# A change to a kernel

A Trainium2 kernel in Tile. Each change is traced through the code before it is run; then its result is given, and at the end why.

## The inputs

From the reference program:

~~~python
D_MODEL = 1024
BATCH = 1
SEQ = 1024
DEPTH = 1
GRID_W = 64
CTX_LEN = 256
D_BRANCH = D_MODEL // 2
NA_HEAD_DIM = 64
NA_HEADS = D_BRANCH // NA_HEAD_DIM
WIN_ROWS = 8
WIN_COLS = 16
Q_COLS = 16
BAND_COLS = min(Q_COLS + WIN_COLS, GRID_W)
SHORT_CONV_W = 3
CONF_CONV_W = 31
N_BRANCH = 3
EPS = 1e-6
NEG_INF = -1e30
A_Q = 0 * D_BRANCH
A_K = 1 * D_BRANCH
A_V = 2 * D_BRANCH
A_Z = 3 * D_BRANCH
B_B = 4 * D_BRANCH
B_C = 5 * D_BRANCH
B_V = 6 * D_BRANCH
B_Z = 7 * D_BRANCH
C_GLU = 8 * D_BRANCH
C_Z = 10 * D_BRANCH
GATES = 11 * D_BRANCH
D_IN = GATES + N_BRANCH * D_MODEL
kernel_name = 'hybrid_na_shortconv_conformer_dit'
_drawn_inputs = setup_inputs
def setup_inputs(seed: int = 0) -> dict:
    key = jax.random.key(seed)
    ks = jax.random.split(key, 20)
    def nrm(k, shape, scale):
        return jax.random.normal(k, shape, jnp.float32) * scale
    return {
        'x': nrm(ks[0], (BATCH, SEQ, D_MODEL), 1.0),
        'c': nrm(ks[1], (BATCH, D_MODEL), 1.0),
        'ctx': nrm(ks[2], (BATCH, CTX_LEN, D_MODEL), 1.0),
        'c_ctx': nrm(ks[3], (D_MODEL,), 1.0),
        'norm_g': 1.0 + nrm(ks[4], (DEPTH, D_MODEL), 0.05),
        'w_ada': nrm(ks[5], (DEPTH, D_MODEL, 3 * D_MODEL), D_MODEL ** -0.5),
        'b_ada': nrm(ks[6], (DEPTH, 3 * D_MODEL), 0.02),
        'w_in': nrm(ks[7], (DEPTH, D_MODEL, D_IN), D_MODEL ** -0.5),
        'q_norm_g': 1.0 + nrm(ks[8], (DEPTH, NA_HEAD_DIM), 0.05),
        'k_norm_g': 1.0 + nrm(ks[9], (DEPTH, NA_HEAD_DIM), 0.05),
        'rpb': nrm(ks[10], (DEPTH, NA_HEADS, 2 * WIN_ROWS - 1, 2 * WIN_COLS - 1), 0.1),
        'conv_short_w': nrm(ks[11], (DEPTH, SHORT_CONV_W, D_BRANCH), SHORT_CONV_W ** -0.5),
        'conv_conf_w': nrm(ks[12], (DEPTH, CONF_CONV_W, D_BRANCH), CONF_CONV_W ** -0.5),
        'conv_conf_b': nrm(ks[13], (DEPTH, D_BRANCH), 0.02),
        'ln_conf_g': 1.0 + nrm(ks[14], (DEPTH, D_BRANCH), 0.05),
        'ln_conf_b': nrm(ks[15], (DEPTH, D_BRANCH), 0.02),
        'w_out_a': nrm(ks[16], (DEPTH, D_BRANCH, D_MODEL), D_BRANCH ** -0.5),
        'w_out_b': nrm(ks[17], (DEPTH, D_BRANCH, D_MODEL), D_BRANCH ** -0.5),
        'w_out_c': nrm(ks[18], (DEPTH, D_BRANCH, D_MODEL), D_BRANCH ** -0.5),
        'w_o': nrm(ks[19], (DEPTH, D_MODEL, D_MODEL), D_MODEL ** -0.5),
    }
def setup_inputs(seed=0):
    import zlib
    import numpy as np
    out = dict(_drawn_inputs(seed))
    spreads = {}
    factors = {'ctx': 3.369,
     'q_norm_g': 8.0,
     'k_norm_g': 8.0,
     'rpb': 49.503,
     'conv_conf_b': 8.0,
     'ln_conf_g': 7.172,
     'ln_conf_b': 27.228}
    for name, (base, spread) in spreads.items():
        noise = np.random.default_rng([zlib.crc32(name.encode()), seed]).standard_normal(out[name].shape)
        drawn = base * np.exp(spread * noise) if base else spread * noise
        out[name] = __import__('jax').numpy.asarray(drawn.astype(out[name].dtype))
    for name, factor in factors.items():
        out[name] = (out[name] * factor).astype(out[name].dtype)
    return out
~~~

## The kernel

This version passes the check below. Parts that the changes do not touch are left out, as marked.

~~~python
from contextlib import ExitStack
import concourse.bass as bass
import concourse.tile as tile
from concourse import mybir
from concourse._compat import with_exitstack
from concourse.masks import make_identity
F32 = mybir.dt.float32
F32R = mybir.dt.float32r
BF16 = mybir.dt.bfloat16
AF = mybir.ActivationFunctionType
ALU = mybir.AluOpType
AX = mybir.AxisListType
PSUM = bass.MemoryType.PSUM
DRAM = bass.MemoryType.DRAM
P = 128
D = 1024
KT = 8
S = 1024
L = 256
EPS = 1e-6
HD = 64
IMG_W = 48
TYPE_OFF = (0, 288, 672)
MASK_N = 960
MASK_PAD = 1024
WARM = 10
NT = 2
ROWS = 14
LAG = 3
EARLY = 6
RAW1 = 6
CTX_AT = (8, 3, 3, 3)
LO_POOL, LO_POOL2, W_POOL = (7,), (4, 5, 6, 7), (0, 1, 2, 4, 5, 6)
CTX_ROWS = {0: 1, 1: 2, 2: 3, 3: 4, 4: 5, 5: 6, 6: 7, 7: 7}
@with_exitstack
def tile_hybrid(ctx: ExitStack, tc, x, xT, cx, cond, crow, ng, w_ada, b_ada, wqkv, wz,
# ... lines 37 to 39 left out
    cst = ctx.enter_context(tc.tile_pool(name="cst", bufs=1))
    hctx = ExitStack()
    hp_pool = hctx.enter_context(tc.tile_pool(name="hT", bufs=1))
    edge = ctx.enter_context(tc.tile_pool(name="edge", bufs=1, side="right"))
    edge.tile([P, 32], F32, name="edge")
    rp = ctx.enter_context(tc.tile_pool(name="rp", bufs=6, side="right"))
    wctx = ExitStack()
    wp = wctx.enter_context(tc.tile_pool(name="w", bufs=9, side="right"))
    dram = ctx.enter_context(tc.tile_pool(name="dram", bufs=1, space=DRAM))
    mctx = ExitStack()
    ps_m = mctx.enter_context(tc.tile_pool(name="ps_m", bufs=2, space=PSUM))
    ps_q = mctx.enter_context(tc.tile_pool(name="ps_q", bufs=1, space=PSUM))
    cst.tile([P, 56], F32, name="pad0")
    ident = cst.tile([P, P], F32, name="ident")
    make_identity(nc, ident)
    ones = cst.tile([P, P], F32, name="ones")
    pool.memset(ones, 1.0)
    half_neg = cst.tile([P, 8], F32, name="half_neg")
    pool.memset(half_neg, -0.5)
    def const(src, shape, name):
        t = cst.tile(shape, F32, name=name)
        nc.sync.dma_start(t, src)
        return t
    def rsqrt_mean(dst, ss, n, k):
        pool.tensor_scalar(out=dst, in0=ss, scalar1=1.0 / n, scalar2=EPS, op0=ALU.mult, op1=ALU.add)
        pool.tensor_tensor(out=dst, in0=dst, in1=half_neg[:, :k], op=ALU.pow)
    def split_chunk(src, n, lo_eng, raw=None):
        wp = state["wp"]
        if raw is None:
            raw = wp.tile([P, 384], F32, tag="wr", name="wr", bufs=3)
            nc.sync.dma_start(raw[:, :n], src)
        hi = wp.tile([P, 384], F32R, tag="wh", name="wh")
        act.copy(hi[:, :n], raw[:, :n])
        lo = wp.tile([P, 384], F32R, tag="wl", name="wl")
        state["lo"] = lo_eng.tensor_tensor(out=lo[:, :n], in0=raw[:, :n], in1=hi[:, :n].bitcast(F32), op=ALU.subtract)
        return hi, lo
    def load_w(src, kts, lo_eng):
        parts = []
        for k0 in range(0, kts, 3):
            n = min(3, kts - k0)
            hi, lo = split_chunk(src[:, k0 * P : (k0 + n) * P], n * P, lo_eng)
            for i in range(n):
                parts.append((hi[:, i * P : (i + 1) * P], lo[:, i * P : (i + 1) * P]))
        return parts
    def mm3(ps, terms):
        n = len(terms)
        for i, (ah, al, bh, bl) in enumerate(terms):
            pe.matmul(ps, ah, bh, start=i == 0, stop=False)
            pe.matmul(ps, ah, bl, start=False, stop=False)
            pe.matmul(ps, al, bh, start=False, stop=i == n - 1)
    def qkv_weights(hp):
        return [split_chunk(wqkv[hp, :, k * 384 : (k + 1) * 384], 384, (dve, pool)[k % 2]) for k in range(KT)]
    vd = [dram.tile([S, P], F32, name=f"vd{i}") for i in range(4)]
    yad = [dram.tile([P, S], F32, name=f"yad{i}") for i in range(4)]
    ud = [dram.tile([P, S], F32, name=f"ud{i}") for i in range(4)]
    zad = [dram.tile([P, S], F32, name=f"zad{i}") for i in range(4)]
    zbd = [dram.tile([P, S], F32, name=f"zbd{i}") for i in range(4)]
    ysd = [[[dram.tile([P, S], F32, name=f"ysd{n}{i}{h}") for h in range(2)] for i in range(4)] for n in range(2)]
    zcd = [dram.tile([P, S], F32, name=f"zcd{i}") for i in range(4)]
    cvd = [dram.tile([P, S], F32, name=f"cvd{i}") for i in range(4)]
    gd = [dram.tile([P, S], F32, name=f"gd{i}") for i in range(3 * KT)]
    td = [[dram.tile([P, 512], F32, name=f"td{i}{j}") for j in range(4)] for i in range(4)]
    ZA, BG, CG, BV, BZ, CA, CGL, CZ, GT = 0, 4, 8, 12, 16, 20, 24, 28, 32
    B512 = [slice(0, 512), slice(512, 1024)]
    state = {"wp": wp}
    qg8 = cst.tile([P, 1], F32, name="qg8")
    kgn = cst.tile([P, 1], F32, name="kgn")
    def qkv(hp, w=None, cts=None, first=(), psc=None, mid=None):
        w = w or qkv_weights(hp)
        qT = a1.tile([P, S], F32, tag="qT", name="qT")
        kT = a1.tile([P, 8, P], F32, tag="kT", name="kT")
        kcT = a1.tile([P, L], F32, tag="kcT", name="kcT")
        tms = []
        def image(ts):
            for t in ts:
# ... lines 115 to 117 left out
                else:
                    ps = ps_m.tile([P, 512], F32, tag="m", name="ps")
                    mm3(ps[:, :384], [(hcols(0, k, sl), hcols(1, k, sl), w[k][0], w[k][1]) for k in range(KT)])
                tm = a1.tile([P, 256], F32, tag="tm", name="tm", bufs=5)
                raw = a1.tile([P, 384], F32, tag="raw", name="raw", bufs=3)
# ... lines 123 to 126 left out
                if t % 4 == 3:
                    hf = t // 4
                    ps = ps_q.tile([P, 512], F32, tag="q", name="psq")
# ... lines 130 to 133 left out
                    ps = ps_q.tile([P, 512], F32, tag="q", name="psk")
# ... lines 135 to 139 left out
        def values():
            vb = a1.tile([P, 8, P], F32, tag="vb", name="vb")
            vsrc = vd[hp].rearrange("(r j c) d -> j r c d", r=16, j=8, c=8)
            for j in range(8):
                nc.sync.dma_start(vb[:, j, :], vsrc[j])
            return vb
        def context():
            if not state["vc"]:
                a1.tile([P, 2 * L], F32R, tag="cht", name="cht", bufs=4)
            state["vc"] = 1
            vc = [a1.tile([P, 2, P], F32R, tag=f"vc{h}", name="vc") for h in range(2)]
            pc = psc or [ps_m.tile([P, 512], F32, tag="m", name="psc"), ps_q.tile([P, 512], F32, tag="q", name="psc")]
            for k in range(KT):
                if cts:
                    cht = cts[k // 2][:, k % 2]
                else:
                    cht = a1.tile([P, 2 * L], F32R, tag="cht", name="cht", bufs=4)
# ... lines 157 to 164 left out
            pst_ = ps_q.tile([P, 512], F32, tag="q", name="pskc")
            for t in range(2):
                tm = a1.tile([P, 256], F32, tag="tm", name="tmc", bufs=5)
                raw = a1.tile([P, 384], F32, tag="raw", name="rawc", bufs=3)
# ... lines 169 to 188 left out
        state[hp] = (qT, kT, kcT, vb, vc)
    def norm(ps, dst, n):
        sq = a1.tile([P, 256], F32, tag="sqh", name="sqh", bufs=1)
        act.activation(sq[:, : n * HD], ps, AF.Square)
        ss = cst.tile([P, 4], F32, tag="ssh", name="ssh", bufs=3)
        dve.tensor_reduce(out=ss[:, :n], in_=sq[:, : n * HD].rearrange("p (h d) -> p h d", d=HD), axis=AX.X, op=ALU.add)
        rsqrt_mean(ss[:, :n], ss[:, :n], HD, n)
        dve.tensor_tensor(out=dst.rearrange("p (h d) -> p h d", d=HD), in0=ps.rearrange("p (h d) -> p h d", d=HD),
                          in1=ss[:, :n].rearrange("p (h o) -> p h o", o=1).broadcast_to([P, n, HD]), op=ALU.mult)
    hlf = [[hp_pool.tile([P, 2, 512], F32R, name=f"ha{k}") for k in range(KT)]]
    def hcols(part, k, sl):
        o = sl.start // 512
        return hlf[o][k][:, part, sl.start - o * 512 : sl.stop - o * 512]
    chd = dram.tile([KT, P, 2 * L], F32, name="chd")
    def tmp(name="tmp"):
        return rp.tile([P, 512], F32, tag="tmp", name=name)
    a1ctx = ExitStack()
    a1 = a1ctx.enter_context(tc.tile_pool(name="a1", bufs=1))
    A_t = cst.tile([P, KT, 2], F32, name="A_t")
    state["vc"] = 0
    B_t = cst.tile([P, KT, 2], F32, name="B_t")
    def glu(i, load=None):
        for _ in glu_steps(i, load):
            pass
    def glu_steps(i, load=None):
# ... lines 214 to 216 left out
        for b in range(2):
            ps = ps_m.tile([P, 512], F32, tag="m", name="gps")
# ... lines 219 to 224 left out
        for b in range(2):
            ps = ps_m.tile([P, 512], F32, tag="m", name="aps")
# ... lines 227 to 229 left out
    with tc.tile_pool(name="st", bufs=1) as st, tc.tile_pool(name="ps_t", bufs=1, space=PSUM) as pst:
        zr = rp.tile([P, 512], F32R, tag="tmp", name="zr")
        dve.tensor_copy(zr, half_neg[:, 0:1].broadcast_to([P, 512]))
        warm = pst.tile([P, 512], F32, tag="t", name="warm", bufs=NT)
        for i in range(WARM):
            pe.matmul(warm, zr[:, :P], zr, start=True, stop=True)
        def row4k(name, dt=F32):
            return st.tile([P, D], dt, tag="row", name=name, bufs=ROWS)
        def four(t):
            return t.rearrange("p (a b n) -> p a b n", a=2, b=2)
        def two(t):
            return t.rearrange("p (a n) -> p a n", a=2)
        cond_t = const(cond, [P, KT, 2], "cond_t")
        sig = cst.tile([P, KT, 2], F32, name="sig")
        act.activation(sig, cond_t, AF.Sigmoid)
        dve.tensor_tensor(out=cond_t, in0=cond_t, in1=sig, op=ALU.mult)
        def silu_rows(i):
            r = row4k("sc1") if i else st.tile([P, D], F32, name="sc")
            for h in range(2):
                ps = pst.tile([P, 512], F32, tag="t", name="c_ps", bufs=NT)
                for k in range(4):
                    pe.transpose(out=ps[:, k * P : k * P + P], in_=cond_t[:, 4 * h + k, i : i + 1].broadcast_to([P, P]), identity=ident)
                if i:
                    act.copy(r[:, B512[h]], ps)
                else:
                    dve.tensor_copy(r[:, B512[h]], ps)
            return four(r)
        def load_w_ada(k):
            ws = []
            for j in (1, 0):
                w = four(hp_pool.tile([P, D], F32, tag=f"hb{7 - 2 * k - j}", name="wada") if 2 * k + j < EARLY else row4k("wada"))
                nc.sync.dma_start(w, four(w_ada[j, k]))
                ws.append(w)
            return ws
        def load_x(src, t, x_):
            nc.sync.dma_start(x_, four(src[t * P : (t + 1) * P, :]))
            return x_
        def normed(xt, eng=dve):
            sq = st.tile([P, 2, 2, 256], BF16, tag="sq", name="sq")
            ss = st.tile([P, 1], F32, tag="ss", name="ss", bufs=2)
            act.activation(sq, xt, AF.Square, accum_out=ss)
            rs = st.tile([P, 1], F32, tag="rs", name="rs", bufs=2)
            rsqrt_mean(rs, ss, D, 1)
            eng.tensor_scalar(out=xt, in0=xt, scalar1=rs, scalar2=None, op0=ALU.mult)
            return xt
        def modulated(k, tiles, i, hi, lo, on=act, sub=dve):
            n = len(tiles) * P
            pt = pst.tile([P, 512], F32, tag="t", name="xT_ps", bufs=NT)
# ... lines 278 to 281 left out
            xh = st.tile([P, 512], F32, tag="xh", name="xh", bufs=3)
# ... lines 283 to 290 left out
        b1 = cst.tile([P, KT], F32, name="b1")
        pool.tensor_scalar(out=b1, in0=b_t[:, 8:16], scalar1=1.0, scalar2=None, op0=ALU.add)
        x0 = [load_x(x, t, four(a1.tile([P, D], F32, tag=("qT", "kT", "vb")[t], name="xt")) if t < 3 else four(row4k("xt"))) for t in range(4)]
        wa = [load_w_ada(0)]
        scx = silu_rows(1)
        first = [ps_m.tile([P, 512], F32, tag="m", name="ps") for t in range(2)]
        first += [pst.tile([P, 512], F32, tag="k", name="ps", bufs=3) for t in range(3)]
        first.append(ps_q.tile([P, 512], F32, tag="q", name="ps"))
        dx = st.tile([P, KT, 2], F32, name="dx")
        w0 = []
        def image_ada(k):
            junk = st.tile([P, 2, 2, 256], BF16, tag="junk", name="junk", bufs=1)
            da = st.tile([P, 2], F32, tag="da", name="da", bufs=2)
            for j in range(2):
                dve.scalar_tensor_tensor(out=junk, in0=wa[k][j], scalar=1.0, in1=sc, op0=ALU.mult, op1=ALU.mult,
                                         accum_out=da[:, j : j + 1])
            dve.tensor_scalar(out=A_t[:, k, 0:1], in0=da[:, 0:1], scalar1=b1[:, k : k + 1], scalar2=ng_t[:, k : k + 1], op0=ALU.add, op1=ALU.mult)
            state["ada"] = dve.tensor_scalar(out=B_t[:, k, 0:1], in0=da[:, 1:2], scalar1=b_t[:, k : k + 1], scalar2=None, op0=ALU.add)
        def ctx_ada(i):
            k, j = i // 2, i % 2
            w, d = wa[k][j], dx[:, k, j : j + 1]
            if i not in CTX_ROWS:
                junk = st.tile([P, 2, 2, 256], BF16, tag="junk", name="junk", bufs=1)
                dve.scalar_tensor_tensor(out=junk, in0=w, scalar=1.0, in1=scx, op0=ALU.mult, op1=ALU.mult, accum_out=d)
            else:
                pool.tensor_tensor(out=w, in0=w, in1=scx, op=ALU.mult)
                sq = st.tile([P, 2, 2, 256], BF16, tag="sq", name="sq")
                act.activation(sq, w, AF.Identity, accum_out=d)
# ... lines 319 to 322 left out
        def outer(k, ts):
            for t in ts:
                o, sl = first[t][:, :384], slice(t * P, t * P + P)
                pe.matmul(o, hcols(0, k, sl), w0[k][0], start=k == 0, stop=False)
                pe.matmul(o, hcols(0, k, sl), w0[k][1], start=False, stop=False)
                pe.matmul(o, hcols(1, k, sl), w0[k][0], start=False, stop=k == KT - 1)
        hlf.append([])
        def second(k):
            hlf[1].append(hp_pool.tile([P, 2, 512], F32R, tag=f"hb{k}", name=f"hb{k}"))
            modulated(k, x1, 0, hcols(0, k, slice(512, 768)), hcols(1, k, slice(512, 768)), act, (dve, pool)[k in LO_POOL2])
            outer(k, (4, 5))
# ... lines 334 to 361 left out
        def rest_image():
            x1 = [normed(load_x(x, t, four(row4k("xt")))) for t in (6, 7)]
            for k in range(KT):
                modulated(k, x1, 0, hcols(0, k, slice(768, S)), hcols(1, k, slice(768, S)), (act, dve)[k % 4 > 0])
# ... lines 366 to 371 left out
        def load_rows(src):
            hi, lo = row4k("ghi", F32R), row4k("glo", F32R)
            for o in range(0, D, 384):
                sl = slice(o, min(o + 384, D))
                raw = wp.tile([P, 384], F32, tag="wr", name="wr", bufs=3)
                n = sl.stop - o
                nc.sync.dma_start(raw[:, :n], src[:, sl])
                act.copy(hi[:, sl], raw[:, :n])
                dve.tensor_tensor(out=lo[:, sl], in0=raw[:, :n], in1=hi[:, sl].bitcast(F32), op=ALU.subtract)
            return [(hi[:, k * P : k * P + P], lo[:, k * P : k * P + P]) for k in range(KT)]
        def context_h():
            for k in range(0, KT, 2):
                c = two(row4k("ch0", F32R))
                for i in range(2):
                    modulated(k + i, xc, 1, c[:, i, :L], c[:, i, L:], dve, pool)
                nc.sync.dma_start(chd[k : k + 2].rearrange("k p n -> p k n"), c.bitcast(F32))
                ch0.append(c)
        def middle():
            g = glu_steps(0, load_rows)
            for c in (0, 1, 0):
                context_h() if c else next(g, None)
# ... lines 393 to 397 left out
        qkv(0, w0, ch0, first, [pst.tile([P, 512], F32, tag="k", name="psc", bufs=3) for _ in range(2)], middle)
        w1 = [split_chunk(wqkv[1, :, k * 384 : k * 384 + 384], 384, (dve, pool)[k % 2], w1raw[k] if k < RAW1 else None)
              for k in range(KT)]
    with tc.tile_pool(name="at", bufs=1, reuse_waits="tile") as at, \
            tc.tile_pool(name="ps_s", bufs=1, space=PSUM) as ps_s, \
            tc.tile_pool(name="ps_p", bufs=2, space=PSUM) as ps_p:
        mk = []
        mka = at.tile([P, 2, MASK_PAD], BF16, name="mka")
# ... lines 406 to 414 left out
        for h in range(2):
            t = at.tile([P, S], F32R, name=f"qlz{h}")
# ... lines 417 to 419 left out
        for i in range(4):
            t = at.tile([P, 768], F32, name=f"pbuf{i}")
# ... lines 422 to 424 left out
        def stacks(hp, h):
# ... lines 426 to 428 left out
            qd = at.tile([P, S], F32R, tag=f"qd{h}", name="qd")
            ql = qlz[h]
            ks = at.tile([P, 8, P], F32R, tag=f"ks{h}", name="ks")
            kc = at.tile([P, L], F32R, tag=f"kc{h}", name="kc")
            vs = at.tile([P, 8, P], F32R, tag=f"vs{h}", name="vs")
# ... lines 434 to 443 left out
        def attend(hp):
            ya = at.tile([P, 16, 64], F32, tag="ya", name="ya", bufs=1)
            for h in range(2):
# ... lines 447 to 451 left out
                for hf in range(2):
                    v = at.tile([P, 12, IMG_W], F32, tag="vimg", name="vimg", bufs=2)
                    nc.sync.dma_start(v, rpbs[head, :, 4 - 4 * hf : 16 - 4 * hf])
                    vt.append(v)
                for cb in range(4):
# ... lines 457 to 461 left out
                    for hf in range(2):
                        bias = at.tile([P, 384], F32, tag="bias", name="bias", bufs=3)
# ... lines 464 to 467 left out
                        sl = ps_s.tile([P, 512], F32, tag="sl", name="sl")
                        sc = ps_s.tile([P, 512], F32, tag="sc", name="sc")
# ... lines 470 to 476 left out
                        mn = cst.tile([P, 4], F32, tag="mn", name="mn", bufs=4)
# ... lines 478 to 490 left out
                    py = ps_s.tile([P, 512], F32, tag="py", name="py")
                    for g in range(0, n + 2, 2):
                        m = min(2, n + 2 - g)
                        pp = ps_p.tile([P, 512], F32, tag="pp", name="pp")
# ... lines 495 to 499 left out
                        ph = at.tile([P, 512], F32R, tag="ph", name="ph", bufs=3)
                        act.copy(ph[:, : m * 256], pp[:, : m * 256])
                        plo = at.tile([P, 512], F32R, tag="plo", name="plo", bufs=3)
                        dve.tensor_tensor(out=plo[:, : m * 256], in0=pp[:, : m * 256], in1=ph[:, : m * 256].bitcast(F32), op=ALU.subtract)
                        for c in range(m):
                            a = chunks[g + c][1]
                            cs_ = slice(c * 256, c * 256 + 256)
                            pe.matmul(py[:, :256], a, ph[:, cs_], start=g + c == 0, stop=False)
                            state["py"] = pe.matmul(py[:, :256], a, plo[:, cs_], start=False, stop=g + c == n + 1)
                    yl = at.tile([P, 256], F32, tag="yl", name="yl", bufs=2)
                    act.copy(yl[hs], py[os, :256])
                    dve.tensor_tensor(out=ya[hs, :, cb * 16 : cb * 16 + 16],
                                      in0=py[hs, :256].rearrange("p (r c) -> p r c", c=16),
                                      in1=yl[hs].rearrange("p (r c) -> p r c", c=16), op=ALU.add)
            nc.sync.dma_start(yad[hp], ya.rearrange("p r c -> p (r c)"))
        def plain(ct, dst, gate=False):
            w = load_w(wz[ct], KT, pool)
            for b in range(2):
                ps = ps_m.tile([P, 512], F32, tag="m", name="zaps")
                mm3(ps, [(w[k][0], w[k][1], hcols(0, k, B512[b]), hcols(1, k, B512[b])) for k in range(KT)])
                t = tmp("flt")
                act.activation(t, ps, AF.Sigmoid)
                if not gate:
                    dve.tensor_tensor(out=t, in0=ps, in1=t, op=ALU.mult)
                nc.sync.dma_start(dst[:, B512[b]], t)
        def h_sums(j):
            def whole(o, k):
                t = tmp("hsum")
                pool.tensor_tensor(out=t, in0=hlf[o][k][:, 0].bitcast(F32), in1=hlf[o][k][:, 1].bitcast(F32), op=ALU.add)
                return t
            def less(i, a, b):
                pool.tensor_tensor(out=b, in0=a, in1=b, op=ALU.subtract)
                nc.sync.dma_start(td[i][j], b)
            t1, b12 = whole(0, j), whole(1, j)
            less(0, b12, t1)
            b22 = whole(1, 4 + j)
            less(2, b22, b12)
            less(1, b22, t1)
            b21 = whole(0, 4 + j)
            less(3, b21, t1)
        for hp in range(4):
            attend(hp)
            if hp < 3:
                qkv(hp + 1, w1 if hp == 0 else None)
            if hp < 3:
                with tc.issue_after(state["bias"].ins):
                    for j in ((0,), (1, 2), (3,))[hp]:
                        h_sums(j)
# ... lines 548 to 554 left out
    sp = sctx.enter_context(tc.tile_pool(name="sp", bufs=1, reuse_waits="tile"))
# ... lines 556 to 558 left out
    def s512(name, tag="s", bufs=5, dt=F32):
        return sp.tile([P, 512], dt, tag=tag, name=name, bufs=bufs)
    def split(hi, lo, src, eng):
        act.copy(hi, src)
        eng.tensor_tensor(out=lo, in0=src, in1=hi.bitcast(F32), op=ALU.subtract)
    def sub(eng, dst, a, b):
        eng.tensor_tensor(out=dst, in0=a, in1=b, op=ALU.subtract)
    def pair(t):
        return t[:, 0], t[:, 1]
    B11 = [pair(hlf[0][j]) for j in range(4)]
    B21 = [pair(hlf[0][4 + j]) for j in range(4)]
    B22 = [pair(hlf[1][4 + j]) for j in range(4)]
    T = [[pair(sp.tile([P, 2, 512], F32R, name=f"T{i}_{j}")) for j in range(4)] for i in (1, 2, 3)]
    T4 = [pair(hlf[1][j]) for j in range(4)]
    def load_t(blocks, i):
        for j in range(4):
            hi, lo = blocks[j]
            nc.sync.dma_start(lo.bitcast(F32), td[i][j])
            split(hi, lo, lo.bitcast(F32), dve)
    for i in (1, 0, 2):
        load_t(T[i], i)
    with tc.issue_after(state["py"].ins):
        for i in (6, 7):
            plain(GT + 2 * KT + i, gd[2 * KT + i], True)
    mctx.close()
    wctx.close()
    gctx = ExitStack()
    wq = gctx.enter_context(tc.tile_pool(name="wq", bufs=1, side="right", reuse_waits="tile"))
    ps_g = gctx.enter_context(tc.tile_pool(name="ps_g", bufs=6, space=PSUM, reuse_waits="tile"))
    ps_c = gctx.enter_context(tc.tile_pool(name="ps_c", bufs=1, space=PSUM, reuse_waits="tile"))
    def bank(name):
        return ps_g.tile([P, 512], F32, tag="g", name=name)
    def conv_steps():
        for i in range(4):
            u = sp.tile([P, 1056], F32, tag="upad", name="upad", bufs=2)
# ... lines 594 to 596 left out
            acc = [ps_c.tile([P, 512], F32, tag=f"cv{b}", name="cv") for b in range(2)]
            for j in range(31):
                for b in range(2):
                    src = u[:, j + b * 512 : j + b * 512 + 512]
                    if j == 0:
                        dve.tensor_scalar(out=acc[b], in0=src, scalar1=cf_t[:, i, 0:1], scalar2=None, op0=ALU.mult)
                    else:
                        dve.scalar_tensor_tensor(out=acc[b], in0=src, scalar=cf_t[:, i, j : j + 1], in1=acc[b], op0=ALU.mult, op1=ALU.add)
                yield
            for b in range(2):
                y = ev("cvo")
                act.activation(y, acc[b], AF.Identity, bias=cfb_t[:, i : i + 1])
                nc.sync.dma_start(cvd[i][:, B512[b]], y)
    conv = conv_steps()
    def conv_step(n):
        for _ in range(n):
            next(conv, None)
    def wsplit(src, eng):
        hi = wq.tile([P, 512], F32R, tag="wh", name="wh", bufs=8)
        lo = wq.tile([P, 512], F32R, tag="wl", name="wl", bufs=8)
        split(hi, lo, src, eng)
        return hi, lo
    def product(ps, w, blocks, first, last):
        for j in range(4):
            ks = slice(j * P, j * P + P)
            wh, wl = w[0][:, ks], w[1][:, ks]
            bh, bl = blocks[j]
            pe.matmul(ps, wh, bh, start=first and j == 0, stop=False, skip_group_check=True)
            pe.matmul(ps, wh, bl, start=False, stop=False, skip_group_check=True)
            pe.matmul(ps, wl, bh, start=False, stop=last and j == 3, skip_group_check=True)
    def add(ps, t, name):
        o = tmp(name)
        dve.tensor_tensor(out=o, in0=ps, in1=t, op=ALU.add)
        return o
    def ev(name):
        return sp.tile([P, 512], F32, tag="ev", name=name, bufs=4)
    def group(ct0, ct1, use0, use1, few=pool):
        raw = []
        for ct in (ct0, ct1):
            r = wq.tile([P, D], F32, tag="wr", name="wr", bufs=3)
            nc.sync.dma_start(r, wz[ct])
            raw += [r[:, :512], r[:, 512:]]
        a11, a12, a21, a22 = raw
        s1, s2, s3, s4 = (s512(f"s{i}") for i in (1, 2, 3, 4))
        a = bank("ga")
        product(a, wsplit(a11, pool), B11, True, True)
        p1 = ev("p1")
        act.copy(p1, a)
        pool.tensor_tensor(out=s1, in0=a21, in1=a22, op=ALU.add)
        sub(pool, s2, s1, a11)
        f = bank("gf")
        product(f, wsplit(s2, pool), T[1], True, True)
        u2 = ev("u2")
        dve.tensor_tensor(out=u2, in0=f, in1=p1, op=ALU.add)
        yield
        c = bank("gc")
        product(c, wsplit(s1, pool), T[0], True, True)
        v = ev("v")
        dve.tensor_tensor(out=v, in0=c, in1=u2, op=ALU.add)
        sub(pool, s3, a11, a21)
        d = bank("gd")
        product(d, wsplit(s3, pool), T[2], True, True)
        use1(1, add(d, v, "c22"))
        conv_step(4)
        product(a, wsplit(a12, pool), B21, False, True)
        use0(0, a)
        sub(few, s4, a12, s2)
        e = bank("ge")
        product(e, wsplit(s4, dve), B22, True, True)
        use0(1, add(e, v, "c12"))
        yield
        product(d, wsplit(a22, few), T4, False, True)
        use1(0, add(d, u2, "c21"))
        conv_step(3)
    def last_two(cts, uses):
        raw, sums = [], []
        for n, (ct0, ct1) in enumerate(cts):
            r = []
            for ct in (ct0, ct1):
                t = sp.tile([P, S], F32, tag="y", name="wry", bufs=2) if n else wq.tile([P, D], F32, tag="wr", name="wr", bufs=3)
                nc.sync.dma_start(t, wz[ct])
                r += [t[:, :512], t[:, 512:]]
            raw.append(r)
        two = range(2)
        def s_(n, a, b, op, name):
            t = s512(name)
            pool.tensor_tensor(out=t, in0=a, in1=b, op=op)
            return t
        x, y, z, d, a = ([None] * 2 for _ in range(5))
        s1 = [s_(n, raw[n][2], raw[n][3], ALU.add, "s1") for n in two]
        for n in two:
            c = bank("gc")
            product(c, wsplit(s1[n], pool), T[0], True, True)
            x[n] = ev("px")
            act.copy(x[n], c)
        s2 = [s_(n, s1[n], raw[n][0], ALU.subtract, "s2") for n in two]
        for n in two:
            f = bank("gf")
            product(f, wsplit(s2[n], pool), T[1], True, True)
            y[n] = ev("py")
            act.copy(y[n], f)
            dve.tensor_tensor(out=x[n], in0=f, in1=x[n], op=ALU.add)
        s3 = [s_(n, raw[n][0], raw[n][2], ALU.subtract, "s3") for n in two]
        for n in two:
            d[n] = bank("gd")
            product(d[n], wsplit(s3[n], pool), T[2], True, True)
            z[n] = add(d[n], x[n], "pz")
        for n in two:
            product(d[n], wsplit(raw[n][3], pool), T4, False, True)
            dve.tensor_tensor(out=y[n], in0=d[n], in1=y[n], op=ALU.add)
        for n in two:
            a[n] = bank("ga")
            product(a[n], wsplit(raw[n][0], pool), B11, True, True)
            for t in (x[n], z[n], y[n]):
                dve.tensor_tensor(out=t, in0=a[n], in1=t, op=ALU.add)
            uses[n][1](1, z[n])
            uses[n][1](0, y[n])
        s4 = [s_(n, raw[n][1], s2[n], ALU.subtract, "s4") for n in two]
        for n in two:
            product(a[n], wsplit(raw[n][1], pool), B21, False, True)
            uses[n][0](0, a[n])
        for n in two:
            e = bank("ge")
            product(e, wsplit(s4[n], dve), B22, True, True)
            dve.tensor_tensor(out=x[n], in0=e, in1=x[n], op=ALU.add)
            uses[n][0](1, x[n])
    open_ = []
    def run(*args):
        g = group(*args)
        next(g)
        if open_:
            next(open_.pop(), None)
        next(g)
        open_.append(g)
    def gate_out(i):
        def use(b, t):
            o = tmp("gate") if b == 0 else t
            act.activation(o, t, AF.Sigmoid)
            nc.sync.dma_start(gd[i][:, B512[b]], o)
        return use
    def zc_out(i):
        def use(b, t):
            o = tmp("zc")
            act.activation(o, t, AF.Sigmoid)
            dve.tensor_tensor(out=o, in0=t, in1=o, op=ALU.mult)
            nc.sync.dma_start(zcd[i][:, B512[b]], o)
        return use
    gates = iter([KT + k for k in range(KT)] + list(range(KT)) + [2 * KT + k for k in range(KT - 2)])
    def gate_pair():
        i, j = next(gates), next(gates)
        run(GT + i, GT + j, gate_out(i), gate_out(j))
    def spill_split(t, n, i, b, eng):
        hi, lo = (s512(nm, "hs", 4, F32R) for nm in ("ysh", "ysl"))
        split(hi, lo, t, eng)
        for h, o in enumerate((hi, lo)):
            nc.sync.dma_start(ysd[n][i][h][:, B512[b]], o.bitcast(F32))
    def a_result(i, b):
        if i < 4:
            y, z = ev("yain"), ev("zain")
            nc.sync.dma_start(y, yad[i][:, B512[b]])
            nc.sync.dma_start(z, zad[i][:, B512[b]])
            pool.tensor_tensor(out=y, in0=z, in1=y, op=ALU.mult)
            spill_split(y, 1, i, b, pool)
    def b_start(i):
        u = sp.tile([P, 1026], F32, tag="bu", name="bu", bufs=1)
        pool.memset(u[:, 0:1], 0.0)
        pool.memset(u[:, 1025:1026], 0.0)
        held = {}
        def meet(b, t):
            if b == 0 and b not in held:
                c = tmp("c11")
                act.copy(c, t)
                t = c
            if b in held:
                pool.tensor_tensor(out=u[:, 1 + b * 512 : 513 + b * 512], in0=held[b], in1=t, op=ALU.mult)
            held[b] = t
        run(CG + i, BV + i, meet, meet, dve)
        return u
    def b_end(i, u):
        y = sp.tile([P, S], F32, tag="y", name="by", bufs=2)
# ... lines 777 to 779 left out
        def last(b, t):
            z = ev("zb")
            nc.sync.dma_start(z, zbd[i][:, B512[b]])
            (pool if b else dve).tensor_tensor(out=z, in0=t, in1=z, op=ALU.mult)
            pool.tensor_tensor(out=z, in0=z, in1=y[:, B512[b]], op=ALU.mult)
            spill_split(z, 0, i, b, dve)
        g = next(gates)
        run(BG + i, GT + g, last, gate_out(g), dve)
    halves = [(i, b) for i in range(4) for b in range(2)]
# ... lines 789 to 796 left out
    for i in range(5):
        if i in (0, 2):
            run(CZ + i, CZ + i + 1, zc_out(i), zc_out(i + 1))
        else:
            gate_pair()
        conv_step(1)
        a_result(*halves.pop(0))
    next(open_.pop(), None)
    conv_step(200)
    rest = list(gates)
    last_two([(GT + rest[0], GT + rest[1]), (GT + rest[2], GT + rest[3])],
             [(gate_out(rest[0]), gate_out(rest[1])), (gate_out(rest[2]), gate_out(rest[3]))])
    gctx.close()
    sctx.close()
    hctx.close()
    wp = ctx.enter_context(tc.tile_pool(name="w2", bufs=9, side="right", reuse_waits="tile"))
    state["wp"] = wp
    kinds = (("mt", 8), ("cv", 4), ("ya0", 4), ("yb", 8), ("ya1", 4), ("bp", 0))
    pools = {n: (ctx.enter_context(tc.tile_pool(name=n, bufs=1, reuse_waits="tile")), k) for n, k in kinds}
    bp = pools["bp"][0]
    ps_x = ctx.enter_context(tc.tile_pool(name="ps_x", bufs=6, space=PSUM, reuse_waits="tile"))
    ps_l = ctx.enter_context(tc.tile_pool(name="ps_l", bufs=2, space=PSUM, reuse_waits="tile"))
    def big(name, n=S, dt=F32):
        return bp.tile([P, n], dt, tag="big", name=name, bufs=10)
    def of(kind, name, dt=F32R):
        p, k = pools[kind]
        return p.tile([P, S], dt, tag=kind, name=name, bufs=k)
    lng_t = const(lng, [P, 4], "lng_t")
    lnb_t = const(lnb, [P, 4], "lnb_t")
    cst.tile([P, 16], F32, name="pad1")
    onesr = cst.tile([P, P], F32R, name="onesr")
    cst.tile([P, 112], F32, name="pad2")
    act.copy(onesr, ones)
    def loaded(src, name, t=None):
        t = big(name) if t is None else t
        nc.sync.dma_start(t, src)
        return t
    def loaded_y(n, i, name):
        out = []
        for h in range(2):
            t = of(("ya0", "ya1")[i // 2] if n else "yb", name)
            nc.sync.dma_start(t.bitcast(F32), ysd[n][i][h])
            out.append(t)
        return out
    mt = [None] * KT
    mfin = []
    def merge(br, ys, beside=lambda dm, b: None):
        for dm in range(KT):
            w = load_w(wout[br, dm], 4, dve if dm % 2 else pool)
            gs = loaded(gd[br * KT + dm], "gs")
            if br == 1:
                mt[dm] = of("mt", "mt", F32)
            for b in range(2):
                sl = B512[b]
                ps = ps_x.tile([P, 512], F32, tag="x", name="ops")
                mm3(ps, [(w[k][0], w[k][1], ys[k][0][:, sl], ys[k][1][:, sl]) for k in range(4)])
                if br == 1:
                    dve.tensor_tensor(out=mt[dm][:, sl], in0=ps, in1=gs[:, sl], op=ALU.mult)
                else:
                    dve.tensor_tensor(out=gs[:, sl], in0=ps, in1=gs[:, sl], op=ALU.mult)
                    (pool if br == 0 else dve).tensor_tensor(out=mt[dm][:, sl], in0=mt[dm][:, sl], in1=gs[:, sl], op=ALU.add)
                beside(dm, b)
            if br == 2:
                place = ("ya0", "ya0", "ya1", "ya1", "cv", "cv", None, None)[dm]
                mh, ml = (of(place, n) if place else big(n, dt=F32R) for n in ("mh", "ml"))
                for b in range(2):
                    split(mh[:, B512[b]], ml[:, B512[b]], mt[dm][:, B512[b]], dve)
                mfin.append((mh, ml))
    yb_s = [loaded_y(0, i, "yb") for i in range(4)]
    cv = []
    yc_s = []
    ya_s = []
    gate = cst.tile([P, KT], F32, name="gate")
    def ltmp(name):
        return bp.tile([P, 512], F32, tag="ltmp", name=name, bufs=2)
    def col_sums(src_fn, res):
        for b in range(2):
            ps = ps_l.tile([P, 512], F32, tag="l", name="sums")
            ready = []
            def total(i, hi, lo):
                pe.matmul(ps, onesr, hi, start=i == 0, stop=False)
                pe.matmul(ps, onesr, lo, start=False, stop=i == 3)
            for i in range(4):
                s = src_fn(i, b)
                hi = bp.tile([P, 512], F32R, tag="lnh", name="lnh", bufs=3)
                lo = bp.tile([P, 512], F32R, tag="lnl", name="lnl", bufs=3)
                split(hi, lo, s, dve)
                ready.append((i, hi, lo))
                if i:
                    total(*ready.pop(0))
                yield
            total(*ready.pop(0))
            res.append(ps)
    def square(i, b):
        t = ltmp("sq")
        act.activation(t, cv[i][:, B512[b]], AF.Square)
        return t
    def norm_steps():
        cv.extend(loaded(cvd[i], "cvin", of("cv", "cvin", F32)) for i in range(4))
        yield
        sums = []
        yield from col_sums(lambda i, b: cv[i][:, B512[b]], sums)
        for b in range(2):
            for i in range(4):
                dve.scalar_tensor_tensor(out=cv[i][:, B512[b]], in0=sums[b], scalar=-1.0 / 512, in1=cv[i][:, B512[b]], op0=ALU.mult, op1=ALU.add)
                yield
        sums = []
        yield from col_sums(square, sums)
        var = cst.tile([P, KT], F32, name="var")
        for b in range(2):
            for t in range(4):
                j = ltmp("junk")
                dve.tensor_tensor_reduce(j[:, :P], sums[b][:, t * P : (t + 1) * P], ident, 1.0, 0.0, ALU.mult, ALU.add,
                                         var[:, b * 4 + t : b * 4 + t + 1])
            yield
        rsqrt_mean(var, var, 512, KT)
        yield
        rstd = []
        diags = []
        for b in range(2):
            j = ltmp("diag")
            for t in range(4):
                dve.tensor_scalar(out=j[:, t * P : t * P + P], in0=ident, scalar1=var[:, b * 4 + t : b * 4 + t + 1], scalar2=None, op0=ALU.mult)
            diags.append(j)
        yield
        yield
        for b in range(2):
            ps = ps_l.tile([P, 512], F32, tag="l", name="rstd")
            pe.matmul(ps, ones, diags[b], start=True, stop=True)
            rstd.append(ps)
        yield
        for i in range(4):
            z = loaded(zcd[i], "zcin")
            yh, yl_ = (of("yb", n) for n in ("ych", "ycl"))
            for b in range(2):
                c = cv[i][:, B512[b]]
                dve.tensor_tensor(out=c, in0=rstd[b], in1=c, op=ALU.mult)
                t = ltmp("lsg")
                act.activation(t, c, AF.Sigmoid, bias=lnb_t[:, i : i + 1], scale=lng_t[:, i : i + 1])
                act.activation(c, c, AF.Identity, bias=lnb_t[:, i : i + 1], scale=lng_t[:, i : i + 1])
                pool.tensor_tensor(out=c, in0=c, in1=t, op=ALU.mult)
                yield
                pool.tensor_tensor(out=z[:, B512[b]], in0=z[:, B512[b]], in1=c, op=ALU.mult)
                split(yh[:, B512[b]], yl_[:, B512[b]], z[:, B512[b]], dve)
                yield
            yc_s.append((yh, yl_))
    def gate_steps():
        cr = big("cr")
        nc.sync.dma_start(cr, crow[0:1, :].broadcast_to([P, D]))
        crs = big("crs")
        act.activation(crs, cr, AF.Sigmoid)
        pool.tensor_tensor(out=crs, in0=crs, in1=cr, op=ALU.mult)
        for k in range(KT):
            gw = big("gw")
            nc.sync.dma_start(gw, w_ada[2, k])
            yield
            dve.tensor_tensor_reduce(gw, gw, crs, 1.0, 0.0, ALU.mult, ALU.add, gate[:, k : k + 1])
        dve.tensor_tensor(out=gate, in0=gate, in1=b_t[:, 16:24], op=ALU.add)
    steps = norm_steps()
    gsteps = gate_steps()
    def beside_b(dm, b):
        if (dm, b) == (4, 0):
            ya_s.extend(loaded_y(1, i, "ya") for i in range(4))
        for _ in range(3 if dm > 1 else 0):
            next(steps, None)
    def beside_a(dm, b):
        for _ in range(1 + b):
            next(steps, None)
    merge(1, yb_s, beside_b)
    merge(0, ya_s, beside_a)
    for _ in steps:
        pass
    merge(2, yc_s, lambda dm, b: next(gsteps, None))
    for _ in gsteps:
        pass
    for dm in range(KT):
        w = load_w(wo[dm], KT, pool if dm % 2 else dve)
        xr = big("xr")
        nc.sync.dma_start(xr, xT[dm])
        for b in range(2):
            ps = ps_x.tile([P, 512], F32, tag="x", name="fin")
            sl = B512[b]
            mm3(ps, [(w[k][0], w[k][1], mfin[k][0][:, sl], mfin[k][1][:, sl]) for k in range(KT)])
            o = tmp("o")
            dve.scalar_tensor_tensor(out=o, in0=ps, scalar=gate[:, dm : dm + 1], in1=xr[:, sl], op0=ALU.mult, op1=ALU.add)
            nc.sync.dma_start(out[dm, :, sl], o)
def _mask():
    import numpy as np
    m = np.zeros((2, P, MASK_N), np.float32)
    for hf in range(2):
        for ty, cb in enumerate((0, 1, 3)):
            j0, j1 = max(0, 2 * cb - 1), min(8, 2 * cb + 3)
            r = np.arange(8)[:, None] + 8 * hf
            kr = np.arange(12)[None, :] + 4 * hf
            rs = np.clip(r - 4, 0, 8)
            okr = (kr >= rs) & (kr < rs + 8)
            c = np.arange(16)[:, None] + 16 * cb
            kc = np.arange(j0 * 8, j1 * 8)[None, :]
            st = np.clip(c - 8, 0, 48)
            okc = ((kc >= st) & (kc < st + 16)).reshape(16, j1 - j0, 8)
            ok = okr[:, None, None, :, None] & okc[None, :, :, None, :]
            n = (j1 - j0) * 96
            m[hf, :, TYPE_OFF[ty] : TYPE_OFF[ty] + n] = np.where(ok, 0.0, 1e30).reshape(P, n)
    return m
def arrays(i):
# ... lines 1002 to 1009 left out
    return {
        "x": c(x),
        "xT": c(x.T).reshape(KT, P, S),
        "cx": c(a["ctx"][0]),
        "cond": c(np.stack([a["c"][0], a["c_ctx"]], -1).reshape(KT, P, 2).transpose(1, 0, 2)),
        "crow": c(a["c"].reshape(1, D)),
# ... lines 1016 to 1019 left out
        "wz": c(w_in[:, 1536:].reshape(KT, P, 56, P).transpose(2, 1, 0, 3)).reshape(56, P, D),
        "wout": c(np.stack([a[n][0] for n in ("w_out_a", "w_out_b", "w_out_c")])
                  .reshape(3, 4, P, KT, P).transpose(0, 3, 2, 1, 4)).reshape(3, KT, P, 512),
        "wo": c(a["w_o"][0].reshape(KT, P, KT, P).transpose(2, 1, 0, 3)).reshape(KT, P, D),
        "qg": c(np.tile(a["q_norm_g"][0], 2).reshape(P, 1)),
        "kg": c(np.tile(a["k_norm_g"][0], 2).reshape(P, 1)),
# ... lines 1026 to 1033 left out
def build(ins):
    import concourse.bacc as bacc
    nc = bacc.Bacc("TRN2", target_bir_lowering=False, num_devices=1, dynamic_dma_scratch_size=1024)
    aps = {n: nc.dram_tensor(f"in_{n}", v.shape, F32, kind="ExternalInput").ap() for n, v in ins.items()}
    out = nc.dram_tensor("out_0", (KT, P, S), F32, kind="ExternalOutput").ap()
    with tile.TileContext(nc, schedule_with_timeline_sim=True) as tc:
        tile_hybrid(tc, **aps, out=out)
    return nc
def kernel(**inputs):
    from concourse.bass_utils import run_bass_kernel_spmd
    import numpy as np
    ins = arrays(inputs)
    nc = build(ins)
    r = run_bass_kernel_spmd(nc, [{f"in_{n}": v for n, v in ins.items()}], core_ids=[0])
    return np.ascontiguousarray(r.results[0]["out_0"].reshape(D, S).T).reshape(1, S, D)
~~~

## The check

Each version is built for the chip and then run in the instruction-level simulator with its race detector on. The run must end, and the outputs must be finite and agree with the reference within bounds. A version can fail by a data race, a semaphore race, a deadlock, NaN or inf, wrong values, a read of memory that it has not written, or a refusal by the build. The simulator fills memory that was never written with NaN and refuses most reads of bytes that still belong to an earlier tile. Tile gives a tile its slot at its first write; tiles of one tag take their slots in the order in which the code first writes them, while other ready work may be reordered; a deadlock over slots is found when the kernel is built.

## Change 1, to the kernel above

~~~diff
--- before.py
+++ after.py
@@ -809,15 +809,26 @@
     gctx.close()
     sctx.close()
     hctx.close()
-    wp = ctx.enter_context(tc.tile_pool(name="w2", bufs=9, side="right", reuse_waits="tile"))
-    state["wp"] = wp
+    w2 = ctx.enter_context(tc.tile_pool(name="w2", bufs=1, side="right", reuse_waits="tile"))
+    def wraw(src):
+        raw = w2.tile([P, 512], F32, tag="wr", name="wr", bufs=4)
+        nc.sync.dma_start(raw, src)
+        return raw
+    def w512(src, eng):
+        hi = w2.tile([P, 512], F32R, tag="wh", name="wh", bufs=6)
+        lo = w2.tile([P, 512], F32R, tag="wl", name="wl", bufs=6)
+        split(hi, lo, src, eng)
+        return hi, lo
+    def load4(src, eng):
+        hi, lo = w512(wraw(src), eng)
+        return [(hi[:, k * P : k * P + P], lo[:, k * P : k * P + P]) for k in range(4)]
     kinds = (("mt", 8), ("cv", 4), ("ya0", 4), ("yb", 8), ("ya1", 4), ("bp", 0))
     pools = {n: (ctx.enter_context(tc.tile_pool(name=n, bufs=1, reuse_waits="tile")), k) for n, k in kinds}
     bp = pools["bp"][0]
     ps_x = ctx.enter_context(tc.tile_pool(name="ps_x", bufs=6, space=PSUM, reuse_waits="tile"))
     ps_l = ctx.enter_context(tc.tile_pool(name="ps_l", bufs=2, space=PSUM, reuse_waits="tile"))
     def big(name, n=S, dt=F32):
-        return bp.tile([P, n], dt, tag="big", name=name, bufs=10)
+        return bp.tile([P, n], dt, tag="big", name=name, bufs=7)
     def of(kind, name, dt=F32R):
         p, k = pools[kind]
         return p.tile([P, S], dt, tag=kind, name=name, bufs=k)
@@ -842,7 +853,7 @@
     mfin = []
     def merge(br, ys, beside=lambda dm, b: None):
         for dm in range(KT):
-            w = load_w(wout[br, dm], 4, dve if dm % 2 else pool)
+            w = load4(wout[br, dm], dve if dm % 2 else pool)
             gs = loaded(gd[br * KT + dm], "gs")
             if br == 1:
                 mt[dm] = of("mt", "mt", F32)
@@ -854,14 +865,23 @@
                     dve.tensor_tensor(out=mt[dm][:, sl], in0=ps, in1=gs[:, sl], op=ALU.mult)
                 else:
                     dve.tensor_tensor(out=gs[:, sl], in0=ps, in1=gs[:, sl], op=ALU.mult)
-                    (pool if br == 0 else dve).tensor_tensor(out=mt[dm][:, sl], in0=mt[dm][:, sl], in1=gs[:, sl], op=ALU.add)
+                    (pool if br == 0 or b == 0 else dve).tensor_tensor(out=mt[dm][:, sl], in0=mt[dm][:, sl], in1=gs[:, sl], op=ALU.add)
                 beside(dm, b)
             if br == 2:
-                place = ("ya0", "ya0", "ya1", "ya1", "cv", "cv", None, None)[dm]
-                mh, ml = (of(place, n) if place else big(n, dt=F32R) for n in ("mh", "ml"))
-                for b in range(2):
-                    split(mh[:, B512[b]], ml[:, B512[b]], mt[dm][:, B512[b]], dve)
-                mfin.append((mh, ml))
+                j = dm % 4
+                if dm < 4:
+                    part(MB11, "ya0", j, mt[j][:, :512])
+                    pool.tensor_tensor(out=mt[j][:, :512], in0=mt[j][:, 512:], in1=mt[j][:, :512], op=ALU.subtract)
+                    part(MT1, "ya1", j, mt[j][:, :512])
+                else:
+                    part(MB21, "cv", j, mt[dm][:, :512])
+                    part(MB22, None, j, mt[dm][:, 512:])
+    MB11, MB21, MB22, MT1, MT2, MT3, MT4 = ([None] * 4 for _ in range(7))
+    def part(blocks, kind, j, src):
+        t = of(kind, "mb") if kind else bp.tile([P, S], F32R, tag="mb", name="mb", bufs=4)
+        t = t.rearrange("p (a n) -> p a n", a=2)
+        blocks[j] = pair(t)
+        split(*blocks[j], src, dve)
     yb_s = [loaded_y(0, i, "yb") for i in range(4)]
     cv = []
     yc_s = []
@@ -961,7 +981,8 @@
             next(steps, None)
     def beside_a(dm, b):
         for _ in range(1 + b):
-            next(steps, None)
+            if next(steps, 0) == 0:
+                next(gsteps, None)
     merge(1, yb_s, beside_b)
     merge(0, ya_s, beside_a)
     for _ in steps:
@@ -969,17 +990,69 @@
     merge(2, yc_s, lambda dm, b: next(gsteps, None))
     for _ in gsteps:
         pass
-    for dm in range(KT):
-        w = load_w(wo[dm], KT, pool if dm % 2 else dve)
-        xr = big("xr")
-        nc.sync.dma_start(xr, xT[dm])
-        for b in range(2):
-            ps = ps_x.tile([P, 512], F32, tag="x", name="fin")
-            sl = B512[b]
-            mm3(ps, [(w[k][0], w[k][1], mfin[k][0][:, sl], mfin[k][1][:, sl]) for k in range(KT)])
+    def third_sums(blocks, kind, a, b):
+        for j in range(4):
+            o = a(j) if kind == "mt" else b(j)
+            dve.tensor_tensor(out=o, in0=a(j), in1=b(j), op=ALU.subtract)
+            part(blocks, kind, j, o)
+    first, second = (lambda j: mt[j][:, :512]), (lambda j: mt[j][:, 512:])
+    b21, b22 = (lambda j: mt[4 + j][:, :512]), (lambda j: mt[4 + j][:, 512:])
+    def fin_bank(name):
+        return ps_x.tile([P, 512], F32, tag="x", name=name)
+    def part_sum(name):
+        return bp.tile([P, 512], F32, tag=("lnh", "lnl")[state["ps"] % 2], name=name, bufs=3)
+    def fin(d0):
+        def put(n, b, t):
             o = tmp("o")
-            dve.scalar_tensor_tensor(out=o, in0=ps, scalar=gate[:, dm : dm + 1], in1=xr[:, sl], op0=ALU.mult, op1=ALU.add)
-            nc.sync.dma_start(out[dm, :, sl], o)
+            dve.scalar_tensor_tensor(out=o, in0=t, scalar=gate[:, d0 + n : d0 + n + 1], in1=xr[n][:, B512[b]], op0=ALU.mult, op1=ALU.add)
+            nc.sync.dma_start(out[d0 + n, :, B512[b]], o)
+        state["ps"] = state.get("ps", 1) + 1
+        a11, a12, a21, a22 = (wraw(wo[d0 + n][:, B512[h]]) for n in range(2) for h in range(2))
+        s12, s34 = big("s12"), big("s34")
+        s1, s2, s3, s4 = s12[:, :512], s12[:, 512:], s34[:, :512], s34[:, 512:]
+        a = fin_bank("fa")
+        product(a, w512(a11, pool), MB11, True, True)
+        p1 = part_sum("p1")
+        act.copy(p1, a)
+        pool.tensor_tensor(out=s1, in0=a21, in1=a22, op=ALU.add)
+        c = fin_bank("fc")
+        product(c, w512(s1, pool), MT1, True, True)
+        v = part_sum("v")
+        dve.tensor_tensor(out=v, in0=c, in1=p1, op=ALU.add)
+        sub(pool, s2, s1, a11)
+        sub(pool, s4, a12, s2)
+        e = fin_bank("fe")
+        product(e, w512(s4, pool), MB22, True, True)
+        x = part_sum("x")
+        act.copy(x, e)
+        product(a, w512(a12, pool), MB21, False, True)
+        xr = [loaded(xT[d0 + n], "xr") for n in range(2)]
+        put(0, 0, a)
+        sub(pool, s3, a11, a21)
+        yield
+        f = fin_bank("ff")
+        product(f, w512(s2, pool), MT2, True, True)
+        dve.tensor_tensor(out=v, in0=f, in1=v, op=ALU.add)
+        dve.tensor_tensor(out=p1, in0=f, in1=p1, op=ALU.add)
+        pool.tensor_tensor(out=x, in0=x, in1=v, op=ALU.add)
+        put(0, 1, x)
+        d = fin_bank("fd")
+        product(d, w512(s3, pool), MT3, True, True)
+        dve.tensor_tensor(out=v, in0=d, in1=v, op=ALU.add)
+        put(1, 1, v)
+        yield
+        product(d, w512(wraw(wo[d0 + 1][:, B512[1]]), pool), MT4, False, True)
+        dve.tensor_tensor(out=p1, in0=d, in1=p1, op=ALU.add)
+        put(1, 0, p1)
+        yield
+    third_sums(MT2, "yb", b22, first)
+    f0, f1, f2, f3 = (fin(d) for d in (0, 2, 4, 6))
+    next(f0)
+    third_sums(MT3, "yb", b22, second)
+    next(f1)
+    third_sums(MT4, "mt", b21, first)
+    for f in (f0, f1, f0, f2, f1, f2, f3, f3, f2, f3):
+        next(f)
 def _mask():
     import numpy as np
     m = np.zeros((2, P, MASK_N), np.float32)
~~~

### Trace

1. The diff, in order:
   - Pool `w2` gets `wr` (4 × 2048 B), `wh` and `wl` (6 × 2048 B each), with helpers `wraw`, `w512`, `load4`. The final `state["wp"]` assignment goes.
   - `big` drops from 10 to 7 slots.
   - `merge` loads through `load4`. For `br == 2`, half 0 of the add moves to `pool`, and the `mh`/`ml` splits become `part(...)` into tags `ya0`, `ya1`, `cv` and new tag `mb` (4 × 4096 B).
   - `beside_a` advances `gsteps` once `steps` ends.
   - The final dense product becomes a seven-product block scheme: `third_sums`, generator `fin` (three stages, four instances), PSUM tag `x`, partial sums in tags `lnh`/`lnl`.

2. Names. `part`, `MB11` and the rest are defined after `merge` but before its first call. `first` and `second` rebind the early bank list and the early def; their printed users (`outer`, the `qkv(0, ...)` call) belong to the first phase. `load_w` and `split_chunk` still read `state["wp"]`, but their printed calls after `wctx.close()` are all replaced. `x`, `f`, `d`, `a` inside `fin` are locals, and `xr` is bound before the first `put`. No name is unbound.

3. Algebra: do the blocks match? `merge` leaves b11 in `MB11`, then overwrites the half with b12 − b11 = T1 and splits it into `MT1`. `third_sums(MT2, "yb", b22, first)` puts b22 − T1 = T2 in `first`. `MT3` is b22 − b12. For `"mt"`, `o = a(j)`, so T4 = b21 − T2.
   - `put(0, 0, a)`: a11·b11 + a12·b21.
   - `v` = c + p1, then + f, giving U4. `x` = e + U4 is c12, with s4 = a12 − s2.
   - `v` + d is c22. `p1` + f = U2, and (d + a22·T4) + U2 is c21.
   
   These equal the outputs of `group`. `p1` and `x` are read by later stages only in the order given. Operand slices: `wo[d0 + n][:, B512[h]]` is [128, 512], four 128-column k blocks, as `product` indexes them. The stage-3 load is `wo[d0 + 1][:, B512[1]]`, which is a22.

4. Is overwriting the halves of `mt` safe? `part(MB11, ...)` reads `mt[j][:, :512]` before `pool.tensor_tensor(out=mt[j][:, :512], ...)`, and `part(MT1, ...)` follows it. `MB21` is split before `third_sums(MT4, ...)` changes b21. b22 itself is never overwritten. Tile tracks these tile accesses, so the cross-engine orders close.

5. Slots for the blocks:
   - `ya0` and `ya1`: four old tiles each, last read in `merge(0)`. Four new ones each are written in `merge(2)`.
   - `cv`: four old tiles, last used in `norm_steps`, drained before `merge(2)`.
   - `yb`: eight `ych`/`ycl`, last read by `merge(2)`; `MT2` plus `MT3` take 4 + 4.
   - `mt`: eight live, and `MT4` needs a ninth. At j = 0 the subtract reads `mt[4]` and `mt[0]`; that is the last access to `mt[0]`, and the split reads `mt[4]`. So `mt[0]` frees before the new tile's first write. At j = 3, `mt[3]` frees likewise.
   
   None of these waits on its own successor.

6. Does `big` with 7 slots deadlock? `f0` stage 1 takes s12, s34, xr, xr (4). `f1` stage 1 asks for four more, so its second `xr` is the eighth. It needs `f0`'s s12 or s34, and those are last read by `w512(s2, pool)` and `w512(s3, pool)` in `f0` stage 2. Those splits need `wh`/`wl` slots: `f0` and `f1` stage 1 use eight, freed by products that need `MB11`, `MT1`, `MB22`, `MB21` and the four raws, never that `xr`. `f1`'s raws are DMA'd ahead of it, and `put(0, 0, a)` uses `xr[0]`, the seventh. Even with the sync queue stalled, ScalarE, GpSimd and PE reach the release. At `f2` stage 1, `f0` is finished and `f1` holds two: 6. At `f3`, `f2` holds two: 6.

7. `big` earlier: in `merge(1)` dm = 7, `norm_steps` reaches its final loop (31 yields before it, 36 advances in all). A few `zcin` may wait on `yb` slots while `gs` of dm 7 is already held. At most three `zcin` plus a couple of `gs` stay below 7. `gate_steps` adds `crs`, `cr` and one or two `gw`, and starts only when `next(steps, 0)` returns 0; a yielded `None` does not equal 0. No cycle.

8. Other tags in `fin`. Call counts: each generator gets three `next`s, and there are exactly three yields, so no StopIteration.
   - `state["ps"]` runs 2, 3, 4, 5, so tags are `lnh`, `lnl`, `lnh`, `lnl`, three tiles each. `f2` starts after `f0` stage 3, and `f3` after `f1` stage 3.
   - `wr`: four raws, all last read in stage 1; the stage-3 reload then finds one free.
   - `x`: `fa`, `fc`, `fe` twice is 6. `ff` of `f0` is the seventh, and `f0`'s `fa`, `fc`, `fe` are all drained in its stage 1. `fd` is held from stage 2 to stage 3; the next instance's stage has five others. It closes.

9. PSUM accumulation. `product(a, ..., MB21, False, True)` adds to bank `fa` after `act.copy(p1, a)`. The Trainium skill's PSUM page states that a matmul without `first_mm` adds where the bit is set, and that engine reads and writes do not touch bits. The slot holds that one tile, so no other `first_mm` lands in the bank. Bank `fd` behaves the same.

10. Operand rules. Every `pool` operation in `fin` has SBUF operands (`a21`, `s1`, `x`, `v`). Each VectorE operation has at most one PSUM input (`c`, `f`, `d`, `a`). `hi.bitcast(F32)` on a pair slice matches the use on `hlf`.

11. Space in bytes per partition: mt 32768, cv 16384, ya0 16384, yb 32768, ya1 16384 make 114688. `bp`: 28672 + 4096 + 6144 + 6144 + 16384 = 61440. `w2`: 16 × 2048 = 32768. `rp` 12288, `edge` 128. Sum 221312. The printed `cst` tiles come to roughly 3 KiB, with a few more in lines left out. With 229376 active and a 1024 scratch setting, about 7040 remains for `cst`. Growth over the passing version is 512 − 12288 + 16384 = 4608. It fits by a few KiB; the hidden `cst` tiles are the only unknown.

12. Precision. The scheme adds a few cancelling sums to the output product. It keeps three split terms, and `group` already uses the same form for the input projections. The check's bounds are not printed, so a residual doubt stays.

13. No fault was found. The riskiest new access is the eighth `big` tile in `f1`, closed by `w512(s2, pool)` of `f0` not depending on it. Next is the `MT4` reuse of `mt` slots, closed by the last reads in `third_sums`. Remaining doubts are space and rounding. The forecast is a pass.

Verdict before the run: it passes the check (chance of passing: 84 in 100).

### Result

The version passed the check.

## Why change 1 passed

A near version deadlocked:

~~~text
DeadlockException: Deadlock detected!
Tile wr_11412 (needed by I-11413, InstDMACopy from kernel.py::815) is waiting for a slot of tag 'wr' (without tag= or offset=, a tile's tag is its name) of pool 'w2' (bufs=4); all of that tag's slots are held by wr_11302, wr_11406, wr_11408, wr_11410.
If the tiles on a line above must be live at the same time, raise bufs= for their tag or give some of them another tag.
  line 1119, in kernel: nc = build(ins)
  line 1112, in build: with tile.TileContext(nc, schedule_with_timeline_sim=True) as tc:
~~~

From that version to this one:

~~~diff
--- before.py
+++ after.py
@@ -1042,5 +1042,5 @@
         put(1, 1, v)
         yield
-        product(d, w512(a22, pool), MT4, False, True)
+        product(d, w512(wraw(wo[d0 + 1][:, B512[1]]), pool), MT4, False, True)
         dve.tensor_tensor(out=p1, in0=d, in1=p1, op=ALU.add)
         put(1, 0, p1)
~~~

The tightest place is tag `wr`: `bufs=4`, and each `fin` takes all four in stage 1. `f1`'s stage 1 comes before `f0`'s stage 3 in the code, and the stage-3 split comes after `f1`'s `w512` calls in the first-write order of `wh`, so no `f0` raw may be left for that split to read. In this version `a22` is last read by `pool.tensor_tensor(out=s1, in0=a21, in1=a22, op=ALU.add)`, `a12` by its own `w512`, and `a11` and `a21` by `sub(pool, s3, a11, a21)`, all before the first `yield`. Stage 3 fetches that block again with `wraw(wo[d0 + 1][:, B512[1]])`.

The near version kept `w512(a22, pool)` in stage 3. Its message shows `wr_11412` waiting while `wr_11302`, `wr_11406`, `wr_11408` and `wr_11410` hold the slots: likely `f0`'s `a22` and three raws of `f1`, with `f1`'s `a22` waiting. `f1`'s `s1` needs that tile. The likely closing edge is tag `wh`: `f0`'s stage-3 split comes after `f1`'s `w512(s1, pool)` in first-write order, so `f0` cannot release `a22` first.

The deciding rule: a tile keeps its slot until its last access, for these raws a read, and, from the check text, tiles of one tag are first written in code order.

The trace in hindsight. Step 8 decided it: "four raws, all last read in stage 1; the stage-3 reload then finds one free". That is the line the near version lacked.

Step 6 is false in "`f1` holds two: 6" and "`f2` holds two: 6". `xr[0]` is last read by `put(0, 1, x)` in stage 2 and `s12` and `s34` end there too, so one `xr` remains and the total is 5 each time. The conclusion stands.

Step 13 ranked the `big` tile as riskiest; the near version met `wr`.

Step 11 left the `cst` tiles in omitted lines as an unknown. The pass settles that space and step 12's rounding doubt for the simulator; no chip run is shown.

To carry over. When interleaved generators share a tag with as many slots as one generator's first stage takes, check that no tile of that tag first written before the point where the next generator starts is read after it; reloading late, as `wraw` does here, removes such a read.
